# A change to a kernel

A Trainium2 kernel in Tile for eight cores. Each change is traced through the code before it is run; then its result is given, and at the end why.

## The inputs

From the reference program:

~~~python
D_MODEL = 1024
BATCH = 1
SEQ = 1024
DEPTH = 1
D_MIX = D_MODEL
D_ATTN = D_MIX // 2
D_POOL = D_MIX - D_ATTN
N_DIFF_HEADS = 4
DIFF_QK_DIM = D_ATTN // (2 * N_DIFF_HEADS)
DIFF_V_DIM = 2 * DIFF_QK_DIM
POOL_WINDOWS = (2, 4, 8, 16)
N_POOL_GROUPS = len(POOL_WINDOWS)
POOL_GROUP_DIM = D_POOL // N_POOL_GROUPS
D_IN_PROJ = 3 * D_ATTN + D_POOL
N_EXPERTS = 32
TOP_K = 4
D_FF = D_MODEL
SWIGLU_LIMIT = 7.0
SWIGLU_ALPHA = 1.702
Q_BLOCK = 128
MOE_BLOCK = 128
RMS_EPS = 1e-5
kernel_name = "hymba_style_diffattn_pool_moe_block"
_drawn_inputs = setup_float32
def setup_float32(seed: int = 0) -> dict:
    key = jax.random.key(0)
    ks = jax.random.split(key, 24)
    f32 = jnp.float32
    L = DEPTH
    def nrm(k, shape, scale):
        return jax.random.normal(k, shape, f32) * scale
    return {
        "x": nrm(ks[0], (BATCH, SEQ, D_MODEL), 1.0),
        "norm1_g": 1.0 + nrm(ks[1], (L, D_MODEL), 0.02),
        "w_in": nrm(ks[2], (L, D_MODEL, D_IN_PROJ), D_MODEL ** -0.5),
        "lambda_q1": nrm(ks[3], (L, DIFF_QK_DIM), 0.1),
        "lambda_k1": nrm(ks[4], (L, DIFF_QK_DIM), 0.1),
        "lambda_q2": nrm(ks[5], (L, DIFF_QK_DIM), 0.1),
        "lambda_k2": nrm(ks[6], (L, DIFF_QK_DIM), 0.1),
        "subln_g": 1.0 + nrm(ks[7], (L, DIFF_V_DIM), 0.02),
        "w_pool": nrm(ks[8], (L, N_POOL_GROUPS, POOL_GROUP_DIM, POOL_GROUP_DIM), POOL_GROUP_DIM ** -0.5),
        "b_pool": nrm(ks[9], (L, N_POOL_GROUPS, POOL_GROUP_DIM), 0.01),
        "pool_scale": 1.0 + nrm(ks[10], (L, D_POOL), 0.02),
        "w_out": nrm(ks[11], (L, D_MIX, D_MODEL), D_MIX ** -0.5),
        "norm2_g": 1.0 + nrm(ks[12], (L, D_MODEL), 0.02),
        "router_w": nrm(ks[13], (L, D_MODEL, N_EXPERTS), D_MODEL ** -0.5),
        "router_b": nrm(ks[14], (L, N_EXPERTS), 0.01),
        "w_gate": nrm(ks[15], (L, N_EXPERTS, D_MODEL, D_FF), D_MODEL ** -0.5),
        "b_gate": nrm(ks[16], (L, N_EXPERTS, D_FF), 0.01),
        "w_up": nrm(ks[17], (L, N_EXPERTS, D_MODEL, D_FF), D_MODEL ** -0.5),
        "b_up": nrm(ks[18], (L, N_EXPERTS, D_FF), 0.01),
        "w_down": nrm(ks[19], (L, N_EXPERTS, D_FF, D_MODEL), D_FF ** -0.5),
        "b_down": nrm(ks[20], (L, N_EXPERTS, D_MODEL), 0.01),
        "final_g": 1.0 + nrm(ks[21], (D_MODEL,), 0.02),
    }
def setup_float32(seed=0):
    import zlib
    import numpy as np
    out = dict(_drawn_inputs(seed))
    spreads = {}
    factors = {'lambda_q2': 34.365,
     'b_gate': 8.0,
     'b_up': 22.425,
     'b_down': 8.0,
     'final_g': 7.554,
     'b_pool': 2.893}
    for name, (base, spread) in spreads.items():
        noise = np.random.default_rng([zlib.crc32(name.encode()), seed]).standard_normal(out[name].shape)
        drawn = base * np.exp(spread * noise) if base else spread * noise
        out[name] = __import__('jax').numpy.asarray(drawn.astype(out[name].dtype))
    for name, factor in factors.items():
        out[name] = (out[name] * factor).astype(out[name].dtype)
    return out
def setup_inputs():
    return {k: jnp.asarray(v).astype(jnp.bfloat16) for k, v in setup_float32(0).items()}
~~~

## The kernel

This version passes the check below. Parts that the changes do not touch are left out, as marked.

~~~python
import contextlib
import ml_dtypes
import numpy as np
import concourse.bass as bass
from concourse import mybir
from concourse.kernels.custom_comms.operand import get_peer_info
from concourse.libnrt import PhysicalAddress
BF = mybir.dt.bfloat16
F32 = mybir.dt.float32
HF = mybir.dt.float16
I32 = mybir.dt.int32
ALU = mybir.AluOpType
ACTF = mybir.ActivationFunctionType
AX = mybir.AxisListType
GROUPS = [list(range(8))]
ENGS = [mybir.EngineType.PE, mybir.EngineType.DVE, mybir.EngineType.Activation, mybir.EngineType.SP,
        mybir.EngineType.Pool]
CAP = 256
TRASH = 1024
NEG = -1.0e30
def input_shard_spec():
    four = ("core_a", "core_b")
    return {
        "w_pool": (None, four, None, None),
        "b_pool": (None, four, None),
        "pool_scale": (None, four),
    }
C_ME, C_TRI, C_ONE, C_IOTA, C_PB = 0, 128, 256, 384, 640
N_COMMON = C_PB + 8 * 4 * 5
D_MO, D_M, D_OH = 0, 128, 896
D_TIE, D_ID = D_OH + 8, D_OH + 32
N_CORE = D_ID + 18
R_G1, R_G2, R_SG, R_PS, R_BP, R_BG, R_BU = 0, 8, 16, 17, 18, 32, 48
def _tables():
    q = np.arange(128)
    common = np.zeros((128, N_COMMON), np.float32)
# ... lines 37 to 45 left out
    core = np.zeros((8, 128, N_CORE), np.float32)
    for pid in range(8):
# ... lines 48 to 51 left out
        ):
            diff = 2 * (q[None, :] - q[:, None]) + par - kpar + off
            cnt = np.minimum(2 * q + par + 1, w)[None] if first else w
            m = ((diff >= 0) & (diff < w)) / cnt - (diff == 0)
            core[pid, :, D_M + n * 128:D_M + (n + 1) * 128] = m
# ... lines 57 to 61 left out
    bf = ml_dtypes.bfloat16
    return np.eye(128).astype(bf), common.astype(bf), core.astype(bf)
def kernel(tc, ins, outs):
    nc = tc.nc
# ... lines 66 to 70 left out
    hbuf = nc.dram_tensor("hbuf", [1024 + 256, 1024], BF)
    hcopy = nc.dram_tensor("hcopy", [1024, 1024], BF)
    es = contextlib.ExitStack()
    with es:
# ... lines 75 to 79 left out
        def after(inst, first):
            tc.add_manual_dep(inst.ins, first.ins.name,
                              mybir.DependencyInfo(mybir.DependencyClass.Sync, mybir.DependencyReason.DATA),
                              reason="bulk loads stay behind the exchanges")
        rows = pa.tile([128, 128], BF, name="rows")
        nc.vector.memset(rows[:], 0.0)
        nc.sync.dma_start(rows[0:8, :], ins["norm1_g"][0].rearrange("(k p) -> k p", p=128))
        identt = cst.tile([128, 128], BF, name="identt")
        nc.scalar.dma_start(identt[:], t_ident[:, :])
        ident = identt[:]
        identh_ = cst.tile([128, 128], HF, name="identh_")
        nc.vector.tensor_copy(identh_[:], ident)
        identh = identh_[:]
        X = pa.tile([128, 8, 1024], BF, name="X", tag="X")
        W = pa.tile([128, 8, 4, 128], BF, name="W")
# ... lines 95 to 99 left out
        def load_x(e):
            for j in range(4):
                (nc.sync if j % 2 == 0 else nc.scalar).dma_start(X[:, e * 4 + j, :], xv[e, :, j, :])
        def load_wi(f):
            nc.sync.dma_start(W[:, :, f, :], wv[bass.ds(head, 1), :, :, f, :].rearrange("o p k c -> (o p) k c"))
# ... lines 105 to 109 left out
        def row(r, n, src):
            nc.gpsimd.dma_start(rows[r:r + n, :], src)
# ... lines 112 to 115 left out
        brows = pa.tile([128, 2, 128], BF, name="brows")
# ... lines 117 to 120 left out
        core = cst.tile([128, N_CORE], BF, name="core")
        nc.sync.dma_start(core[:], t_core[bass.ds(pid * 128, 128), :])
        common = cst.tile([128, N_COMMON], BF, name="common")
        nc.sync.dma_start(common[:], t_common[:, :])
        ones = common[:, C_ONE:C_ONE + 128]
        lamt = cst.tile([128, 4, 64], BF, name="lamt")
        for n, key in enumerate(("lambda_q1", "lambda_k1", "lambda_q2", "lambda_k2")):
            nc.gpsimd.dma_start(lamt[:, n, :], ins[key][:, :].to_broadcast([128, 64]))
        wpool = cst.tile([128, 128], BF, name="wpool")
        nc.gpsimd.dma_start(wpool[:], ins["w_pool"][0, 0])
        xo = mid.tile([128, 1024], BF, name="xo")
# ... lines 132 to 134 left out
        g2b = mid.tile([128, 1024], BF, name="g2b")
        nc.sync.dma_start(g2b[:], ins["norm2_g"][:, :].to_broadcast([128, 1024]))
        rw = mid.tile([128, 8, 32], BF, name="rw")
        nc.sync.dma_start(rw[:], ins["router_w"][0].rearrange("(k p) e -> p k e", p=128))
        rbb = mid.tile([128, 32], BF, name="rbb")
        nc.sync.dma_start(rbb[:], ins["router_b"][:, :].to_broadcast([128, 32]))
        wout = wp.tile([128, 8, 1024], BF, name="wout", tag="R", bufs=1)
# ... lines 142 to 144 left out
        zero = cst.tile([128, 512], BF, name="zero")
        nc.gpsimd.memset(zero[:], 0.0)
        wts, dyn = {}, {}
        def plan():
            for e in range(4):
# ... lines 150 to 155 left out
                for kind, q in [(kind, q) for q in range(4) for kind in "gu"] + [("d", q) for q in range(4)]:
                    cq = slice(q * 256, q * 256 + 256)
                    if (e, kind) == (1, "d"):
                        whole = whole or wp.tile([128, 8, 1024], BF, name="wd1", tag="R", bufs=1)
                        t = whole[:, :, cq]
                    else:
                        t = wp.tile([128, 8, 256], BF, name=f"w{kind}{e}{q}", tag="w")[:]
                    wts[e, kind, q] = t
                    src = ins[{"g": "w_gate", "u": "w_up", "d": "w_down"}[kind]][0]
                    src = src.rearrange("e (k p) n -> e p k n", p=128)
                    at = pid * 4 + e if e < 2 else dyn[e - 2]
                    yield nc.sync.dma_start(t, src[bass.ds(at, 1), :, :, cq].rearrange("o p k n -> (o p) k n"))
        loader = plan()
        def pieces(n, gate=None):
            for _ in range(n):
                d = next(loader, None)
                if d is not None and gate is not None:
                    after(d, gate)
# ... lines 174 to 176 left out
        def big(shape, dt, name):
            return ps.tile(shape, dt, name=name, tag="big", bufs=2)
        def one(shape, dt, name):
            return ps.tile(shape, dt, name=name, tag="one", bufs=3)
        mhalf = cst.tile([128, 8], F32, name="mhalf")
        nc.gpsimd.memset(mhalf[:], -0.5)
        def rsqrt(dst, src, n, inv, scale=1.0):
            t = cst.tile([128, 8], F32, name="rs_t", bufs=3)
            nc.vector.tensor_scalar(t[:, :n], src, inv * scale, 1e-5 * scale, ALU.mult, ALU.add)
            nc.gpsimd.tensor_tensor(dst, t[:, :n], mhalf[:, :n], ALU.pow)
        gp = one([128, 8], BF, "gp")
        nc.tensor.transpose(gp[:], rows[0:8, :], ident[0:8, 0:8])
        g1 = cst.tile([128, 8], F32, name="g1")
        nc.vector.tensor_scalar(g1[:], gp[:], 1 / 16, None, ALU.mult)
        def junk():
            return pa.tile([128, 1024], BF, name="junk", tag="Em", bufs=4)
        ss = pa.tile([128, 8], F32, name="ss")
        rstd = pa.tile([128, 8], F32, name="rstd")
        hT = pa.tile([128, 2, 8, 512], HF, name="hT")
        for e in range(2):
            for j in range(4):
                n = e * 4 + j
                if j % 2:
                    nc.scalar.activation(junk()[:], X[:, n, :], ACTF.Square, accum_out=ss[:, n:n + 1])
                else:
                    nc.vector.tensor_tensor_reduce(junk()[:], X[:, n, :], X[:, n, :], 1.0, 0.0,
                                                   ALU.mult, ALU.add, ss[:, n:n + 1])
            rsqrt(rstd[:, e * 4:e * 4 + 4], ss[:, e * 4:e * 4 + 4], 4, 1 / 1024, 1 / 256)
            for k2 in range(4):
                tp = one([128, 2, 4, 128], BF, "tp")
                for kk in range(2):
                    k = 2 * k2 + kk
                    for j in range(4):
                        nc.tensor.transpose(tp[:, kk, j, :], X[:, e * 4 + j, k * 128:(k + 1) * 128], ident)
                k = 2 * k2
                nc.scalar.activation(hT[:, e, k, :], tp[:, 0].rearrange("p a b -> p (a b)"), ACTF.Copy,
                                     scale=g1[:, k:k + 1])
                nc.vector.tensor_scalar(hT[:, e, k + 1, :], tp[:, 1].rearrange("p a b -> p (a b)"),
                                        g1[:, k + 1:k + 2], None, ALU.mult)
        KVU = pa.tile([128, 8, 384], HF, name="KVU")
        kT = pa.tile([128, 2, 512], HF, name="kT")
        q0 = pa.tile([128, 512], HF, name="q0")
        q1 = pa.tile([128, 512], HF, name="q1")
        nc.gpsimd.memset(q0[:], 0.0)
        nc.gpsimd.memset(q1[:], 0.0)
        for e in range(2):
# ... lines 223 to 227 left out
            if e:
                for j in range(4):
                    nc.scalar.activation(KVU[:, 4 + j, 0:128], kp[:, j, :], ACTF.Copy, scale=rstd[:, 4 + j:5 + j])
            else:
                nc.vector.tensor_tensor(KVU[:, 0:4, 0:128], kp[:], rstd[:, 0:4].unsqueeze(2).to_broadcast([128, 4, 128]),
                                        ALU.mult)
        qp = one([128, 512], F32, "qp")
        for k in range(8):
            mm = nc.tensor.matmul(qp[:], W[:, k, 0, :], hT[:, bass.ds(par, 1), k, :].rearrange("p o c -> p (o c)"),
                                  start=k == 0, stop=k == 7)
        with tc.issue_after(mm.ins):
            for e in range(2):
                kt = one([128, 4, 128], HF, "kt")
                for j in range(4):
                    nc.tensor.transpose(kt[:, j, :], KVU[:, e * 4 + j, 0:128], identh)
                (nc.scalar.copy if e else nc.vector.tensor_copy)(kT[:, e, :], kt[:].rearrange("p a b -> p (a b)"))
        nc.vector.tensor_copy(q0[0:64, :], qp[0:64, :])
        nc.scalar.copy(q1[64:128, :], qp[64:128, :])
        rq = pa.tile([128, 4], F32, name="rq")
        nc.vector.tensor_scalar(rq[:], rstd[:, bass.ds(par * 4, 4)], 0.125, None, ALU.mult)
        nrq = pa.tile([128, 4], F32, name="nrq")
        nc.vector.tensor_scalar(nrq[:], rq[:], -1.0, None, ALU.mult)
        lt = cst.tile([128, 2, 64], F32, name="lt")
        nc.gpsimd.tensor_tensor(lt[:, 0], lamt[:, 0], lamt[:, 1], ALU.mult)
        nc.gpsimd.tensor_tensor(lt[:, 1], lamt[:, 2], lamt[:, 3], ALU.mult)
        ls = cst.tile([128, 2], F32, name="ls")
        nc.vector.tensor_reduce(ls[:], lt[:], AX.X, ALU.add)
        le = cst.tile([128, 2], F32, name="le")
        nc.scalar.activation(le[:], ls[:], ACTF.Exp)
        nlam = cst.tile([128, 1], F32, name="nlam")
        nc.vector.scalar_tensor_tensor(nlam[:], le[:, 1:2], -0.2, le[:, 0:1], ALU.add, ALU.subtract)
        SA = pa.tile([128, 8, 64], HF, name="SA")
        SP = pa.tile([128, 8, 64], HF, name="SP")
        so = pa.tile([128, 4], F32, name="so")
        ro = pa.tile([128, 4], F32, name="ro")
        def projvu(e):
            for j2 in range(2):
                vp = one([128, 2, 256], F32, "vp")
                for jj in range(2):
                    j = 2 * j2 + jj
                    n = e * 4 + j
                    for k in range(8):
                        nc.tensor.matmul(vp[:, jj, :], hT[:, e, k, j * 128:(j + 1) * 128], W[:, k, 2:4, :],
                                         start=k == 0, stop=k == 7)
                    nc.scalar.activation(KVU[:, n, 128:384], vp[:, jj, :], ACTF.Copy, scale=rstd[:, n:n + 1])
        st = {}
        O = ps.tile([128, 4, 128], F32, name="O")
        def scores(i):
            n = (i + 1) * 128
            qs = slice(i * 128, n)
            mx = pa.tile([128, 2], F32, name="mx", bufs=3)
            nb = pa.tile([128, 2], F32, name="nb", bufs=3)
            sm = pa.tile([128, 2], F32, name="sm", bufs=4)
            r = pa.tile([128, 2], F32, name="r", bufs=4)
            if i < 2:
                both = big([128, 2, 2, 256], F32, "S")
                Ss = [both[:, 0], both[:, 1]]
            else:
                Ss = [big([128, 2, 512], F32, "S")[:] for _ in range(2)]
            Es = []
            for m, qm in enumerate((q0, q1)):
                S = Ss[m]
                for e, mask in enumerate((common[:, C_ME:C_ME + 128], core[:, D_MO:D_MO + 128])):
                    nc.tensor.matmul(S[:, e, 0:n], qm[:, qs], kT[:, e, 0:n], start=True, stop=False)
                    nc.tensor.matmul(S[:, e, qs], ident, mask, start=False, stop=True)
                if i >= 2:
                    nc.vector.tensor_reduce(mx[:, m:m + 1], S[:, :, 0:n], AX.XY, ALU.max)
# ... lines 295 to 298 left out
            for m in range(2):
                Em = pa.tile([128, 2, 512], HF, name="Em", tag="Em", bufs=4)
# ... lines 301 to 304 left out
            rr = pa.tile([128, 1], F32, name="rr", bufs=4)
            nc.vector.scalar_tensor_tensor(rr[:], r[:, 1:2], sm[:, 0:1], nlam[:], ALU.mult, ALU.mult)
            D = pa.tile([128, 128], HF, name="D", bufs=3)
            nc.vector.tensor_scalar(D[:], ident, rr[:], None, ALU.mult)
            st[i] = (Es[0], Es[1], D, r[:, 0:1])
            return ex_
        def av(i):
            n = (i + 1) * 128
            E0, E1, D, r0 = st[i]
            ATs = pa.tile([128, 2, 512], HF, name="ATs", bufs=2)
            for e in range(2):
                AT = one([128, 512], F32, "AT")
                for j in range(i + 1):
                    js = slice(j * 128, (j + 1) * 128)
                    nc.tensor.matmul(AT[:, js], E0[:, e, js], ident, start=True, stop=False)
                    nc.tensor.matmul(AT[:, js], E1[:, e, js], D[:], start=False, stop=True)
                (nc.scalar.copy if e else nc.vector.tensor_copy)(ATs[:, e, 0:n], AT[:, 0:n])
            for e in range(2):
                for j in range(i + 1):
# ... lines 324 to 326 left out
        jo = pa.tile([128, 128], BF, name="jo")
        def subln(lo, hi):
            rsqrt(ro[:, lo:hi], so[:, lo:hi], hi - lo, 1 / 128)
            OT = one([128, 4, 128], HF, "OT")
            for i in range(lo, hi):
                On = pa.tile([128, 128], HF, name="On", bufs=3)
                nc.vector.tensor_scalar(On[:], O[:, i, :], ro[:, i:i + 1], st[i][3], ALU.mult, ALU.mult)
                tr = nc.tensor.transpose(OT[:, i, :], On[:], identh)
            return tr, nc.scalar.mul(SA[:, 2 * lo:2 * hi, :], OT[:, lo:hi, :].rearrange("p i (d c) -> p (i d) c", d=2), sg[:])
        def pooling():
            zp = one([128, 4, 128], F32, "zp")
            for i in range(4):
                mm = [(j, c) for j, c in ((i, 4 if i == 0 else 0), (4 + i, 5 if i == 0 else 1))]
                if i:
                    mm += [(i - 1, 2), (3 + i, 3)]
                for t, (j, c) in enumerate(mm):
                    nc.tensor.matmul(zp[:, i, :], KVU[:, j, 256:384], core[:, D_M + c * 128:D_M + (c + 1) * 128],
                                     start=t == 0, stop=t == len(mm) - 1)
            zs = pa.tile([128, 512], HF, name="zs")
            nc.vector.tensor_copy(zs[:], zp[:].rearrange("p a b -> p (a b)"))
# ... lines 347 to 350 left out
        RB = mid.tile([128, 2, 8, 64], HF, name="RB")
# ... lines 352 to 355 left out
        cp = one([128, 128], BF, "cp")
        nc.tensor.transpose(cp[:], rows[:], ident)
        cols = cst.tile([128, 128], F32, name="cols")
        nc.vector.tensor_copy(cols[:], cp[:])
        bp2 = one([128, 2, 128], BF, "bp2")
        for a in range(2):
            nc.tensor.transpose(bp2[:, a, :], brows[:, a, :], ident)
        cand = cst.tile([128, 2, 128], BF, name="cand")
        nc.scalar.copy(cand[:], bp2[:])
        sg = cst.tile([128, 1], F32, name="sg")
        nc.gpsimd.tensor_scalar_mul(sg[:], cols[:, R_SG:R_SG + 1], 0.8)
        psc = cols[:, R_PS:R_PS + 1]
        pbs = cst.tile([128, 1], F32, name="pbs")
        nc.gpsimd.tensor_tensor(pbs[:], psc, cols[:, R_BP:R_BP + 1], ALU.mult)
        with tc.collective(replica_groups=GROUPS, shared_outs=[RB[:]], sems=2) as cc:
# ... lines 371 to 382 left out
            def pooled(fs):
                for f in fs:
                    for half in range(2):
                        c = f % 4
                        mm = nc.tensor.matmul(op[half][:], RB[:, 1, 2 * c:2 * c + 2, :].rearrange("p r c -> p (r c)"),
                                              wout[:, f, half * 512:half * 512 + 512], start=f == 4, stop=False)
                return mm
            mm = pooled((4, 5, 6))
            with tc.issue_after(mm.ins):
                subln(2, 4)
                tr, sa = subln(0, 2)
            inc_a = cc.remote_dma_broadcast_einops(RB[:, 0], SA[:], remote_sem=cc.sems[1],
                                                   rearrange="R p S c -> S p R c")
            with tc.issue_after(tr.ins):
                pooled((7,))
            cc.wait_inc(cc.sems[1], inc_a, acquire=[RB[:, 0]])
        pieces(5, sa)
        identf = cst.tile([128, 128], F32, name="identf")
        nc.gpsimd.tensor_copy(identf[:], ident)
        rwg = mid.tile([128, 8, 32], F32, name="rwg")
        nc.gpsimd.tensor_tensor(rwg[:], rw[:], cols[:, R_G2:R_G2 + 8].unsqueeze(2).to_broadcast([128, 8, 32]), ALU.mult)
        x1 = mid.tile([128, 1024], F32, name="x1")
        s2 = mid.tile([128, 2], F32, name="s2")
        xx = pa.tile([128, 2, 1024], F32, name="xx", tag="X")
# ... lines 407 to 416 left out
        t2 = mid.tile([128, 1], F32, name="t2")
        nc.vector.tensor_scalar(t2[:], s2[:, 0:1], s2[:, 1:2], 1e-5, ALU.add, ALU.add)
        r2 = mid.tile([128, 1], F32, name="r2")
        nc.gpsimd.tensor_tensor(r2[:], t2[:], mhalf[:, 0:1], ALU.pow)
        for half in range(2):
            hs = slice(half * 512, half * 512 + 512)
            with tc.issue_after(xadd.ins):
                nc.vector.tensor_tensor(xg1[:, hs], x1[:, hs], g2b[:, hs], ALU.mult)
            xt = one([128, 4, 128], F32, "xt")
            for k in range(4):
                nc.tensor.transpose(xt[:, k, :], x1[:, half * 512 + k * 128:half * 512 + (k + 1) * 128], identf[:])
            nc.scalar.copy(x1T[:, half * 4:half * 4 + 4, :], xt[:])
        h2 = mid.tile([128, 1024], BF, name="h2")
        nc.vector.tensor_scalar(h2[:, 0:512], xg1[:, 0:512], r2[:], None, ALU.mult)
        nc.scalar.activation(h2[:, 512:1024], xg1[:, 512:1024], ACTF.Copy, scale=r2[:])
        Gall = mid.tile([128, 8, 32], F32, name="Gall")
        with tc.collective(replica_groups=GROUPS, shared_outs=[hbuf[0:1024, :], Gall[:]], sems=2) as cc:
# ... lines 434 to 438 left out
            lg = mid.tile([128, 32], F32, name="lg")
            nc.vector.scalar_tensor_tensor(lg[:], lp[:], r2[:], rbb[:], ALU.mult, ALU.add)
            v8 = mid.tile([128, 8], F32, name="v8")
            nc.vector.max(v8[:], lg[:])
            nv = mid.tile([128, 1], F32, name="nv")
            nc.vector.tensor_scalar(nv[:], v8[:, 0:1], -1.0, None, ALU.mult)
            ex = mid.tile([128, 32], F32, name="ex")
            exi = nc.scalar.activation(ex[:], lg[:], ACTF.Exp, bias=nv[:])
            nc.vector.tensor_copy(v8[:, 4:8], v8[:, 0:1].to_broadcast([128, 4]))
            rest = mid.tile([128, 32], F32, name="rest")
            nc.vector.match_replace(rest[:], v8[:], lg[:], -3.0e38)
            G = mid.tile([128, 32], F32, name="G")
            nc.vector.tensor_tensor(G[:], rest[:], lg[:], ALU.not_equal)
            er = mid.tile([128, 1], F32, name="er")
            nc.vector.tensor_tensor_reduce(ex[:], G[:], ex[:], 1.0, 0.0, ALU.mult, ALU.add, er[:])
            nc.vector.reciprocal(er[:], er[:])
            nc.vector.tensor_scalar(G[:], ex[:], er[:], None, ALU.mult)
            with tc.issue_after(exi.ins):
                nc.scalar.activation(nv[:], nv[:], ACTF.Silu)
            inc_g = cc.remote_dma_broadcast_einops(Gall[:], G[:], remote_sem=cc.sems[1],
# ... lines 459 to 467 left out
        Gl = mo.tile([128, 8, 4], F32, name="Gl")
        got = nc.vector.tensor_copy(Gl[:, :, 0:2], Gall[:, :, bass.ds(pid * 4, 2)])
        pieces(2, got)
        fgb = mo.tile([128, 1024], BF, name="fgb")
        nc.sync.dma_start(fgb[:], ins["final_g"][:].unsqueeze(0).to_broadcast([128, 1024]))
        bdn = mo.tile([128, 1024], BF, name="bdn")
        nc.gpsimd.memset(bdn[:], 0.0)
        nc.sync.dma_start(bdn[0:32, :], ins["b_down"][0])
        mask = mo.tile([128, 8, 4], BF, name="mask")
        maskall = mo.tile([128, 8, 32], BF, name="maskall")
        R5 = mo.tile([128, 8, 4, 5], BF, name="R5")
        nc.gpsimd.tensor_copy(R5[:].rearrange("p a b c -> p (a b c)"), common[:, C_PB:C_PB + 160])
        posm = mo.tile([128, 4, 8], F32, name="posm")
        left = mo.tile([128, 4], I32, name="left")
        words = mo.tile([128, 2], I32, name="words")
        cts = mo.tile([128, 4], F32, name="cts")
        def tables(lo, after=None):
            sl = slice(lo, lo + 2)
            nc.vector.tensor_scalar(mask[:, :, sl], Gl[:, :, sl], 0.0, None, ALU.is_gt)
            pp = pm.tile([128, 8, 2], F32, name="pp", tag="s", bufs=1)
            with tc.issue_after(after.ins) if after is not None else contextlib.ExitStack():
                nc.tensor.matmul(pp[:], common[:, C_TRI:C_TRI + 128], mask[:, :, sl], start=True, stop=False)
            for b in range(7):
                nc.tensor.matmul(pp[:, b + 1:8, :], ones, mask[:, b:b + 1, sl].to_broadcast([128, 7 - b, 2]),
# ... lines 492 to 496 left out
        def width_word(lo, flag):
            wf = mo.tile([128, 2], F32, name="wf", bufs=2)
            nc.vector.tensor_scalar(wf[:], cts[:, lo:lo + 2], 32.0, float(CAP), ALU.max, ALU.min)
            wd = mo.tile([128, 1], F32, name="wd", bufs=2)
            nc.vector.scalar_tensor_tensor(wd[:], wf[:, 1:2], 256.0, wf[:, 0:1], ALU.mult, ALU.add)
            if flag is None:
                return nc.vector.tensor_scalar(words[:, lo // 2:lo // 2 + 1], wd[:], -257.0, None, ALU.add)
            else:
                return nc.vector.scalar_tensor_tensor(words[:, lo // 2:lo // 2 + 1], wd[:], -257.0, flag, ALU.add, ALU.add)
        tables(0)
        iota = common[:, C_IOTA:C_IOTA + CAP]
        toff = mo.tile([128, 2], F32, name="toff")
        nc.gpsimd.iota(toff[:], [[128, 2]], base=TRASH, channel_multiplier=1, allow_small_or_imprecise_dtypes=True)
        idxs, gsl, xgs = {}, {}, {}
        def pick(pos, lo=0, hi=8, Sel=None, neg=None):
            if Sel is None:
                Sel = mo.tile([128, 8, CAP], BF, name="Sel", bufs=2)
            for b in range(lo, hi):
                if neg is not None and b > 6:
                    nc.scalar.activation(Sel[:, b, :], iota, ACTF.Square, bias=neg[:, b:b + 1])
                    nc.scalar.activation(Sel[:, b, :], Sel[:, b, :], ACTF.Relu, scale=-1.0, bias=1.0)
                else:
                    nc.vector.tensor_scalar(Sel[:, b, :], iota, pos[:, b:b + 1], None, ALU.is_equal)
            return Sel
        def select(Sel, r5, src, after=None):
            lp2 = pm.tile([128, 2, 5], F32, name="lp2", tag="s", bufs=1)
            ls2 = mo.tile([128, 2, 5], F32, name="ls2", bufs=5)
            ig = mo.tile([128, 2], I32, name="ig", bufs=5)
            xg = []
            for t in range(2):
                for b in range(8):
                    with tc.issue_after(after.ins) if after is not None else contextlib.ExitStack():
                        pe = nc.tensor.matmul(lp2[:, t, :], Sel[:, b, t * 128:(t + 1) * 128], r5[:, b, :],
                                              start=b == 0, stop=b == 7)
            nc.vector.tensor_copy(ls2[:], lp2[:])
            igs = nc.vector.scalar_tensor_tensor(ig[:], ls2[:, :, 1], 128.0, ls2[:, :, 0], ALU.mult, ALU.add)
            for t in range(2):
                g = mo.tile([128, 1024], BF, name="xg", bufs=8)
                last = nc.gpsimd.indirect_dma_start(
                    g[:], None, src[:, :], bass.IndirectOffsetOnAxis(ap=ig[:, t:t + 1], axis=0))
                xg.append(g)
            tv = mo.tile([128, 2], F32, name="tv", bufs=5)
            nc.vector.tensor_scalar(tv[:], ls2[:, :, 2], -1.0, 1.0, ALU.mult, ALU.add)
            isx = mo.tile([128, 2], I32, name="isx", bufs=5)
            nc.vector.tensor_tensor(tv[:], tv[:], toff[:], ALU.mult)
            dv = nc.vector.tensor_tensor(isx[:], tv[:], ig[:], ALU.add)
            gs = mo.tile([128, 2], F32, name="gs", bufs=5)
            nc.vector.tensor_tensor(gs[:], ls2[:, :, 3], ls2[:, :, 4], ALU.add)
            nc.vector.tensor_scalar(gs[:], gs[:], 1 / 1.702, None, ALU.mult)
            return xg, isx, gs, last, pe, dv, igs
        def lists(e, Sel=None, after=None):
            Sel = Sel if Sel is not None else pick(posm[:, e, :])
            xgs[e], idxs[e], gsl[e], last, pe, dv, igs = select(Sel, R5[:, :, e, :], hbuf, after)
            return last, pe, dv, igs
        def xpose(xg):
            xT = mo.tile([128, 8, CAP], BF, name="xT", bufs=2)
            for t in range(2):
                tp = pm.tile([128, 8, 128], BF, name="tpx", tag="tp", bufs=2)
                for k in range(8):
                    mm = nc.tensor.transpose(tp[:, k, :], xg[t][:, k * 128:(k + 1) * 128], ident)
                nc.scalar.copy(xT[:, 0:4, t * 128:(t + 1) * 128], tp[:, 0:4])
                ev = nc.vector.tensor_copy(xT[:, 4:8, t * 128:(t + 1) * 128], tp[:, 4:8])
            return xT, mm, ev
        work = []
        for w in range(2):
            work.append([mo.tile([128, CAP], F32 if c == "g" else BF, name=f"work{w}{c}") for c in "gsu"])
            for t in work[-1][1:]:
                nc.gpsimd.memset(t[:], 0.0)
        b7 = mo.tile([128, 1], F32, name="b7")
        nc.gpsimd.memset(b7[:], 7 * 1.702)
        yTs = [mo.tile([128, 8, CAP], BF, name=f"yTs{w}") for w in range(2)]
        for t in yTs:
            nc.gpsimd.memset(t[:], 0.0)
        npos = mo.tile([128, 8], F32, name="npos")
        nc.vector.tensor_scalar(npos[:], posm[:, 0, :], -1.0, None, ALU.mult)
        last, pe, dv, igs = lists(0, pick(posm[:, 0, :], neg=npos))
        pieces(4, last)
        shapes = []
        def widths(n):
            engs = (nc.tensor, nc.vector, nc.scalar)
            word = nc.values_load(words[0:1, n:n + 1], engines=ENGS if n == 0 else ENGS[:3], min_val=0, max_val=(1 << 17) - 1)
            for i in range(2):
                shapes.append([eng.shape_register(2 * n + i) for eng in engs])
            for j, eng in enumerate(engs):
                eng.move_shape([shapes[2 * n][j], shapes[2 * n + 1][j]], [[(1, (word & 255) + 1)], [(1, ((word >> 8) & 255) + 1)]])
            return word
        with tc.issue_after(igs.ins):
            nc.vector.tensor_scalar(maskall[:], Gall[:], 0.0, None, ALU.is_gt)
            ct = pm.tile([128, 32], F32, name="ct", tag="y", bufs=2)
            for b in range(8):
                pe = nc.tensor.matmul(ct[:], ones, maskall[:, b, :], start=b == 0, stop=b == 7)
            cnt = mo.tile([128, 8, 4], F32, name="cnt")
            ctc = nc.vector.tensor_copy(cnt[:].rearrange("p c s -> p (c s)"), ct[:])
            own = core[:, D_OH:D_OH + 8]
            oh8 = mo.tile([128, 2, 8], F32, name="oh8")
            nc.vector.tensor_tensor(oh8[:], cnt[:, :, 0:2].rearrange("p c s -> p s c"),
                                    own.unsqueeze(1).to_broadcast([128, 2, 8]), ALU.mult)
            nc.vector.tensor_reduce(cts[:, 0:2], oh8[:], AX.X, ALU.add)
            flag = mo.tile([128, 1], F32, name="flag")
            nc.vector.tensor_reduce(flag[:], cnt[:].rearrange("p c s -> p (c s)"), AX.X, ALU.max)
            nc.vector.tensor_scalar(flag[:], flag[:], float(CAP), 65536.0, ALU.is_gt, ALU.mult)
            wop = width_word(0, flag[:])
        wm = pm.tile([128, 512], F32, name="wm", tag="gu", bufs=3)
        with tc.issue_after(pe.ins):
            for n in range(5):
                wmm = nc.tensor.matmul(wm[:], ident, common[:, 0:512], start=n == 0, stop=n == 4)
        with tc.issue_after(wmm.ins):
            word0 = widths(0)
        pieces(26 - 9 - 3 - 5 - 2 - 4, last)
        xT, mm, ev = xpose(xgs[0])
        with tc.issue_after(igs.ins):
            Sel1 = pick(posm[:, 1, :], 0, 3)
        with tc.issue_after(wop.ins):
            Sel1 = pick(posm[:, 1, :], 3, 8, Sel1)
        last, pe, dv, _ = lists(1, Sel1, mm)
        V = nc.vector
        bgs = mo.tile([128, 2, 2, 8], F32, name="bgs")
        bgd = mo.tile([128, 2, 2, 8], F32, name="bgd")
        own_b = cols[:, R_BG:R_BG + 32].rearrange("p (a s f) -> p a s f", a=2, s=2)
        nc.gpsimd.tensor_scalar(bgs[:, 0], own_b[:, 0], -1.0, 7.0, ALU.mult, ALU.add)
        nc.gpsimd.tensor_scalar_add(bgs[:, 1], own_b[:, 1], 1.0)
        def hidden(aT, f, wg, wu, xT, b_g, b_u, sr):
            gu = pm.tile([128, 2, CAP], F32, name="gu", tag="gu", bufs=3)
            for a, wt in enumerate((wg, wu)):
                for k in (4, 5, 6, 7, 0, 1, 2, 3):
                    hmm = nc.tensor.matmul(gu[:, a, :].shape_from_register(sr[0]), wt[:, k, :],
                                     xT[:, k, :].shape_from_register(sr[0]), start=k == 4, stop=k == 3)
            gm, sl, um = work[f % 2]
            nc.scalar.activation(gm[:].shape_from_register(sr[2]), gu[:, 0, :].shape_from_register(sr[2]), ACTF.Relu,
                                 scale=-1.0, bias=b_g)
            hact = nc.scalar.activation(sl[:].shape_from_register(sr[2]), gm[:].shape_from_register(sr[2]), ACTF.Silu,
                                 scale=-1.702, bias=b7[:])
            nc.vector.tensor_scalar(um[:].shape_from_register(sr[1]), gu[:, 1, :].shape_from_register(sr[1]),
                                    b_u, 8.0, ALU.add, ALU.min)
            return nc.vector.scalar_tensor_tensor(aT[:, f, :], um[:], -6.0, sl[:], ALU.max, ALU.mult), hmm, hact
        def down(yT, ds, wd, aT, sr):
            yps = [pm.tile([128, CAP], F32, name="yp", tag="y", bufs=2) for _ in ds]
            for fs in (range(7), (7,)) if len(ds) > 1 else (range(8),):
                for d, yp in zip(ds, yps):
                    for f in fs:
                        dmm = nc.tensor.matmul(yp[:].shape_from_register(sr[0]), wd(d)[:, f, :],
                                         aT[:, f, :].shape_from_register(sr[0]), start=f == 0, stop=f == 7)
            for d, yp in zip(ds, yps):
                leave(yT, d, yp, sr)
            return dmm
        def leave(yT, d, yp, sr):
            if d % 2:
                nc.vector.tensor_scalar(yT[:, d, :].shape_from_register(sr[1]), yp[:].shape_from_register(sr[1]),
                                        1.0, None, ALU.mult)
            else:
                nc.scalar.activation(yT[:, d, :].shape_from_register(sr[2]), yp[:].shape_from_register(sr[2]),
                                     ACTF.Copy)
        def put(yT, lo, hi, t, gs, rowv, ix):
            tp = pm.tile([128, hi - lo, 128], BF, name="tpy", tag="tp", bufs=2)
            for d in range(lo, hi):
                nc.tensor.transpose(tp[:, d - lo, :], yT[:, d, t * 128:(t + 1) * 128], ident)
            yb = mo.tile([128, (hi - lo) * 128], BF, name="yb", tag="yb", bufs=4)
            nc.vector.tensor_scalar(yb[:], tp[:].rearrange("p a b -> p (a b)"), gs[:, t:t + 1], None, ALU.mult)
            return nc.gpsimd.indirect_dma_start(
                rowv, bass.IndirectOffsetOnAxis(ap=ix[:, t:t + 1], axis=0), yb[:], None, compute_op=ALU.add)
        def overflow():
            def tiles(n, shape):
                return [wp.tile(shape, BF, name="ov", tag="w") for _ in range(n)]
# ... lines 660 to 674 left out
                        def load(key, t):
                            src = ins[key][0].rearrange("e (k p) n -> e p k n", p=128)
                            for q in range(4):
                                nc.sync.dma_start(t[q][:], src[bass.ds(ex, 1), :, :, q * 256:q * 256 + 256]
                                                  .rearrange("o p k n -> (o p) k n"))
# ... lines 680 to 694 left out
        def more(slot, first, n, H, A, wg, wu, Sel, xTo, aTo, load):
            def bank():
                return pm.tile([128, 512], F32, name="ob", tag="gu", bufs=3)
            load("w_gate", wg)
            load("w_up", wu)
            pos = mo.tile([128, 8], F32, name="pos", bufs=2)
            V.tensor_scalar(pos[:], posm[:, slot, :], float(-first), None, ALU.add)
            gsc = mo.tile([128, 8], F32, name="gsc", bufs=2)
# ... lines 703 to 715 left out
            for f in range(8):
# ... lines 717 to 721 left out
                t1 = mo.tile([128, 1024], BF, name="t1", tag="xg", bufs=8)
                t2_ = mo.tile([128, 1024], BF, name="t2_", tag="xg", bufs=8)
                t3_ = mo.tile([128, 512], F32, name="t3_", tag="xg", bufs=8)
# ... lines 725 to 730 left out
            for t in range(n // 128):
                tp = pm.tile([128, 8, 128], BF, name="tps", tag="tp", bufs=2)
                for b in range(8):
                    nc.tensor.transpose(tp[:, b, :], Sel[b // 4][:, b % 4, t * 128:t * 128 + 128], ident)
                V.tensor_copy(xTo[t // 2][:, t % 2 * 2:t % 2 * 2 + 2, :].rearrange("p a c -> p (a c)"),
                              tp[:].rearrange("p a b -> p (a b)"))
            Y = [t[:].rearrange("p a c -> p (a c)").rearrange("p (t n) -> p t n", t=2) for t in Sel]
            for t in range(n // 128):
# ... lines 739 to 754 left out
        def assign():
            tie = core[:, D_TIE:D_TIE + 16]
            Dk = mo.tile([128, 16], F32, name="Dk")
            V.tensor_tensor(Dk[:].rearrange("p (c s) -> p c s", s=2), cnt[:, :, 2:4],
                            tie.rearrange("p (c s) -> p c s", s=2), ALU.add)
            cmpd = mo.tile([128, 16, 16], F32, name="cmpd", tag="bsel", bufs=2)
            V.tensor_tensor(cmpd[:], Dk[:].unsqueeze(1).to_broadcast([128, 16, 16]),
                            Dk[:].unsqueeze(2).to_broadcast([128, 16, 16]), ALU.is_gt)
            rD = mo.tile([128, 16], F32, name="rD")
            V.tensor_reduce(rD[:], cmpd[:], AX.X, ALU.add)
            L = mo.tile([128, 8], F32, name="L")
            V.tensor_tensor(L[:], cnt[:, :, 0], cnt[:, :, 1], ALU.add)
            V.tensor_tensor(L[:], L[:], core[:, D_TIE + 16:D_TIE + 24], ALU.add)
            cmpl = mo.tile([128, 8, 8], F32, name="cmpl")
            rL = mo.tile([128, 8], F32, name="rL")
            ro8 = mo.tile([128, 8], F32, name="ro8")
            r_own = mo.tile([128, 2], F32, name="r_own")
            oh = mo.tile([128, 2, 16], F32, name="oh")
            for n in range(2):
# ... lines 774 to 779 left out
                if n == 0:
                    pick = mo.tile([128, 8, 16], F32, name="pick")
# ... lines 782 to 784 left out
                    pl = mo.tile([128, 8], F32, name="pl")
                    V.tensor_reduce(pl[:], pick[:], AX.X, ALU.add)
                    V.tensor_tensor(L[:], L[:], pl[:], ALU.add)
            eo = mo.tile([128, 2, 16], F32, name="eo")
            eid = mo.tile([128, 4], I32, name="eid")
            V.tensor_tensor(eo[:], oh[:], core[:, D_ID:D_ID + 16].unsqueeze(1).to_broadcast([128, 2, 16]), ALU.mult)
            eidf = mo.tile([128, 2], F32, name="eidf")
            V.tensor_reduce(eidf[:], eo[:], AX.X, ALU.add)
            V.tensor_copy(eid[:, 2:4], eidf[:])
            gsel = mo.tile([128, 8, 16], F32, name="gsel", bufs=2)
# ... lines 795 to 800 left out
            ce = mo.tile([128, 2, 16], F32, name="ce")
# ... lines 802 to 811 left out
            bsel = [mo.tile([128, 2, 8, 16], F32, name="bsel", tag="bsel", bufs=2) for _ in range(2)]
# ... lines 813 to 820 left out
        def puts(e, part, parts):
            nd = 8 // parts
            prev = None
            for t in range(2):
                rowv = hbuf[:, :] if parts == 1 else hbuf[:, :].rearrange("r (h c) -> (r h) c", h=2)
                sc = put(yTs[e % 2], part * nd, part * nd + nd, t, gsl[e], rowv, idxs[e] if parts == 1 else idx2[part])
                scat.setdefault((e, part), []).append(sc)
                if t:
                    tc.declare_no_dep(sc.ins, prev.ins, query=mybir.DependencyQuery.ANY, reason="disjoint rows")
                prev = sc
                if part:
                    for o in scat[e, 0]:
                        tc.declare_no_dep(sc.ins, o.ins, query=mybir.DependencyQuery.ANY, reason="disjoint columns")
        for e in range(4):
            sr = shapes[e]
            aT = mo.tile([128, 8, CAP], BF, name="aT", bufs=2)
            for f in range(8):
                fs = slice(f % 2 * 128, f % 2 * 128 + 128)
                if (e, f) == (0, 2):
                    with tc.issue_after(ev.ins):
                        eid, bsel = assign()
                if (e, f) == (0, 4):
                    tables(2, hmm)
                    Sel2 = pick(posm[:, 2, :], 0, 3)
                if (e, f) in ((0, 5), (0, 6)):
                    with tc.issue_after(hids[-2].ins):
                        Sel2 = pick(posm[:, 2, :], f * 3 - 12, min(f * 3 - 9, 8), Sel2)
                if (e, f) == (0, 7):
                    with tc.issue_after(hids[-1].ins):
                        Sel3 = pick(posm[:, 3, :], 0, 2)
                if (e, f) == (1, 2):
                    for n in range(2):
                        with tc.issue_after(hid.ins):
                            V.tensor_reduce(bgd[:, :, n, :], bsel[n][:], AX.X, ALU.add)
                    V.tensor_scalar(bgd[:, 0], bgd[:, 0], -1.0, 7.0, ALU.mult, ALU.add)
                    V.tensor_scalar(bgd[:, 1], bgd[:, 1], 1.0, None, ALU.add)
                if (e, f) == (1, 4):
                    with tc.issue_after(hid.ins), tc.issue_after(hmm.ins), tc.issue_after(hact.ins):
                        widths(1)
                hid, hmm, hact = hidden(aT, f, wts[e, "g", f // 2][:, :, fs], wts[e, "u", f // 2][:, :, fs], xT,
                       (bgs, bgd)[e // 2][:, 0, e % 2, f:f + 1], (bgs, bgd)[e // 2][:, 1, e % 2, f:f + 1], sr)
                hids.append(hid)
                if f % 2:
                    if (e, f) == (0, 7):
                        pieces(4)
                    elif e:
                        pieces(2)
            nxt = xpose(xgs[e + 1])[0] if e < 3 else None
            if e == 0:
                with tc.issue_after(hids[-1].ins):
                    Sel3 = pick(posm[:, 3, :], 2, 8, Sel3)
            yT = yTs[e % 2]
            parts = 2 if e == 3 else 1
            for part in range(parts):
                nd = 8 // parts
                for d in range(part * nd, part * nd + nd):
                    if d != 1:
                        dmm = down(yT, (0, 1) if d == 0 else (d,),
                             lambda d: wts[e, "d", d // 2][:, :, d % 2 * 128:d % 2 * 128 + 128], aT, sr)
                    if (e, d) == (0, 1):
                        lists(2, Sel2, dmm)
                    if (e, d) == (0, 3):
                        last, _, _, _ = lists(3, Sel3, dmm)
                        pieces(8, last)
                        for side in range(2):
                            t2_ = mo.tile([128, 2], I32, name=f"idx2{side}")
# ... lines 887 to 891 left out
            if e == 0:
                Gb = mid.tile([128, 128], BF, name="Gb")
                nc.gpsimd.memset(Gb[:], 0.0)
                nc.gpsimd.tensor_copy(Gb[:, 0:32], G[:])
                gT = pm.tile([128, 128], BF, name="gT", tag="tp", bufs=2)
                nc.tensor.transpose(gT[:], Gb[:], ident)
                gTs = mid.tile([128, 128], BF, name="gTs")
                nc.scalar.copy(gTs[:], gT[:])
                for half in range(2):
                    hs = slice(half * 512, half * 512 + 512)
                    bp = pm.tile([128, 512], F32, name="bp", tag="y", bufs=2)
                    nc.tensor.matmul(bp[:], gTs[:], bdn[:, hs], start=True, stop=True)
                    nc.vector.tensor_tensor(x1[:, hs], x1[:, hs], bp[:], ALU.add)
            xT = nxt
        fin = es.enter_context(tc.sbuf_pool(name="fin", bufs=1))
        RY = wp.tile([128, 8, 1024], BF, name="RY", tag="R", bufs=1)
        with tc.collective(replica_groups=GROUPS, shared_outs=[RY[:]], sems=2) as cc:
            incs = []
            with tc.issue_after(scat[3, 1][1].ins):
                mark = nc.gpsimd.memset(flag[:], 0.0)
            for h in range(2):
                with tc.issue_after(mark.ins):
                    incs.append(cc.remote_dma_broadcast_einops(
                        RY[:, :, h * 512:h * 512 + 512], hbuf[0:1024, h * 512:h * 512 + 512],
                        remote_sem=cc.sems[h], rearrange="R (S p) n -> S p R n"))
                if h == 0:
                    send = nc.cur_bb.bb.instructions[-1]
                    for o in scat[3, 1]:
                        tc.declare_no_dep(send, o.ins, query=mybir.DependencyQuery.ANY, reason="disjoint columns")
            for h in range(2):
                cc.wait_inc(cc.sems[h], incs[h], acquire=[RY[:, :, h * 512:h * 512 + 512]])
        overflow()
        m8 = lamt[:, 0:2].rearrange("p a c -> p (a c)")
        nc.gpsimd.tensor_scalar(m8, ident, -8.0, None, ALU.mult)
        xh = mo.tile([128, 1024], BF, name="xh", tag="xg", bufs=8)
        xl = mo.tile([128, 1024], BF, name="xl", tag="xg", bufs=8)
        ob = mo.tile([128, 1024], BF, name="ob", tag="xg", bufs=8)
        XF = wp.tile([128, 1024], F32, name="XF", tag="w")
        OA = [wp.tile([128, 8, 256], BF, name=f"OA{c}", tag="w") for c in range(4)]
        s3 = fin.tile([128, 4], F32, name="s3")
        nc.scalar.copy(xh[:], x1[:])
        nc.vector.tensor_tensor(xl[:], x1[:], xh[:], ALU.subtract)
        sps = []
        for c in range(4):
            cs = slice(c * 256, c * 256 + 256)
            sp = pm.tile([128, 256], F32, name="sp", tag="y" if c < 2 else "gu", bufs=2 if c < 2 else 3)
            sps.append(sp)
            nc.tensor.matmul(sp[:], ident, xh[:, cs], start=True, stop=False)
            nc.tensor.matmul(sp[:], ident, xl[:, cs], start=False, stop=False)
            nc.tensor.matmul(sp[:], m8, h2[:, cs], start=False, stop=False)
        for c in range(4):
            cs = slice(c * 256, c * 256 + 256)
            sp = sps[c][:]
            for r in range(8):
                nc.tensor.matmul(sp, ident, RY[:, r, cs], start=False, stop=r == 7)
            nc.scalar.activation(xo[:, cs], sp, ACTF.Square, scale=1 / 32, accum_out=s3[:, c:c + 1])
            nc.vector.tensor_tensor(XF[:, cs], sp, fgb[:, cs], ALU.mult)
        t3 = fin.tile([128, 2], F32, name="t3")
        r3 = fin.tile([128, 1], F32, name="r3")
# ... lines 951 to 953 left out
        for c in range(4):
            cs = slice(c * 256, c * 256 + 256)
            if c % 2:
                nc.vector.tensor_scalar(ob[:, cs], XF[:, cs], r3[:], None, ALU.mult)
            else:
                nc.scalar.activation(ob[:, cs], XF[:, cs], ACTF.Copy, scale=r3[:])
        ov = out[0].rearrange("(d s two) n -> two s d n", two=2, d=8)
        with tc.collective(replica_groups=GROUPS, shared_outs=[o[:] for o in OA], sems=4) as cc:
            for arm in tc.SwitchCoreId([mybir.EngineType.Pool, mybir.EngineType.SP], n=128):
                base = arm.logical - arm.logical % 8
                chip = {pa.to_logical() - base: pa
# ... lines 965 to 971 left out
                for c in range(4):
                    cs = slice(c * 256, c * 256 + 256)
                    if rank == 0:
                        cc.wait_inc(cc.sems[c], sum(p.peer_dma_mask.bit_count() for p in peers), acquire=[OA[c][:]])
                        for h in range(2):
                            nc.sync.dma_start(ov[h][:, 1:8, cs], OA[c][h * 64:h * 64 + 64, 1:8, :])
                    else:
                        peer = peers[rank - 1]
                        cc.remote_dma(OA[c][:, rank, :], ob[:, cs], remote_sem=cc.sems[c], pid=peer.peer_pid,
                                      routing_id=peer.peer_routing_id, dma_engine_mask=peer.peer_dma_mask)
~~~

## The check

Each version is built for the chip and then run in the instruction-level simulator with its race detector on. The run must end, and the outputs must be finite and agree with the reference within bounds. A version can fail by a data race, a semaphore race, a deadlock, NaN or inf, wrong values, a read of memory that it has not written, or a refusal by the build. The simulator fills memory that was never written with NaN and refuses most reads of bytes that still belong to an earlier tile. Tile gives a tile its slot at its first write; tiles of one tag take their slots in the order in which the code first writes them, while other ready work may be reordered; a deadlock over slots is found when the kernel is built. The race detector takes semaphore waits and drains, with what follows from them, as order. Queue order serves between TensorE's matmuls and transposes, except in the row-tile case below; on another engine it does not order a compute instruction's write after an earlier compute instruction's read, whatever the distance. It also counts as data races, when nothing orders them, two engines on one PSUM bank and 32-partition quadrant, reads included; two matmuls from different row tiles of one tiling mode into one bank and quadrant; and two Pool instructions in which different Q7 cores both read or both write the same 16 partitions, the cores being counted from each operand's start partition. A wait on an engine's compute instruction covers its earlier compute instructions. Most reads of SBUF or PSUM bytes last written under another tensor's name are refused, padding included.

## Change 1, to the kernel above

~~~diff
--- before.py
+++ after.py
@@ -554,8 +554,9 @@
                 tp = pm.tile([128, 8, 128], BF, name="tpx", tag="tp", bufs=2)
                 for k in range(8):
                     mm = nc.tensor.transpose(tp[:, k, :], xg[t][:, k * 128:(k + 1) * 128], ident)
-                nc.scalar.copy(xT[:, 0:4, t * 128:(t + 1) * 128], tp[:, 0:4])
+                ea = nc.scalar.copy(xT[:, 0:4, t * 128:(t + 1) * 128], tp[:, 0:4])
                 ev = nc.vector.tensor_copy(xT[:, 4:8, t * 128:(t + 1) * 128], tp[:, 4:8])
+                tc.declare_no_dep(ev.ins, ea.ins, query=mybir.DependencyQuery.ANY, reason="disjoint columns")
             return xT, mm, ev
         work = []
         for w in range(2):
@@ -602,8 +603,14 @@
                 wmm = nc.tensor.matmul(wm[:], ident, common[:, 0:512], start=n == 0, stop=n == 4)
         with tc.issue_after(wmm.ins):
             word0 = widths(0)
+            for n in range(3):
+                wmm = nc.tensor.matmul(wm[:], ident, common[:, 0:512], start=n == 0, stop=n == 2)
         pieces(26 - 9 - 3 - 5 - 2 - 4, last)
-        xT, mm, ev = xpose(xgs[0])
+        with tc.issue_after(wmm.ins):
+            xT, mm, ev = xpose(xgs[0])
+        with tc.issue_after(mm.ins):
+            for n in range(2):
+                mm = nc.tensor.matmul(wm[:], ident, common[:, 0:512], start=n == 0, stop=n == 1)
         with tc.issue_after(igs.ins):
             Sel1 = pick(posm[:, 1, :], 0, 3)
         with tc.issue_after(wop.ins):
~~~

### Trace

1. The hunks, in order.
   - Hunk 1, `xpose`: the ScalarE copy is named `ea`, and `tc.declare_no_dep(ev.ins, ea.ins, query=mybir.DependencyQuery.ANY, ...)` is added for each `t`. It touches PSUM tag `tp` (bufs=2) and SBUF tile `xT`.
   - Hunk 2a: three more matmuls into `wm` (PSUM tag `gu`, bufs=3) after `widths(0)`, with `wmm` rebound.
   - Hunk 2b: `xpose(xgs[0])` is traced under `issue_after(wmm.ins)`.
   - Hunk 2c: two more matmuls into `wm` behind the last transpose, with `mm` rebound. `mm` goes on to `lists(1, Sel1, mm)`.

2. Hunk 2a: are the operands legal and written? The stationary `ident` is 128x128 bf16, and the moving `common[:, 0:512]` is 128x512 bf16, both loaded by DMA much earlier. The output `wm` is 128 x 512 fp32 = 2048 bytes, one bank. The passing loop `for n in range(5)` has the same operands. The new loop gives `start` at n=0 and `stop` at n=2, so the group is complete. No printed line reads `wm`, so its overwritten values reach nothing.

3. Hunks 2a and 2c: can the longer life of `wm` deadlock tag `gu`? The order of first writes is `wm`, then `gu` for (0,0), (0,1), (0,2). The first two take the free slots, and the third needs a released one, such as that of `wm`. The last accessor of `wm` is now the n=1 matmul of hunk 2c. It needs the transposes of `xpose(xgs[0])`, which need `xgs[0]` and two `tp` slots. None of these needs a `gu` tile, and the code writes all of them before `hidden`. No cycle forms.

4. Hunk 2b: does `issue_after(wmm.ins)` bend anything around `xpose`? It adds NoSync edges on TensorE only, so the 16 transposes queue behind the filler matmuls. `wmm` needs `ident`, `common` and, through the block, the earlier filler matmuls. Those follow `pe`, a count matmul over `maskall`. None of that waits on `xT`, so this ordering is acyclic.

5. Hunk 2c: the rebound `mm` is a TensorE instruction, as before. In `select`, `issue_after(after.ins)` places the `lp2` matmuls behind it. `lp2` has tag `s`, bufs=1, and its previous tile is drained by `nc.vector.tensor_copy(ls2[:], lp2[:])` of `lists(0)`. That needs nothing from the fillers. Closed.

6. Hunk 1, the SBUF side: do the two copies share bytes of `xT`? For t=0, `ea` writes `xT[:, 0:4, 0:128]` and `ev` writes `xT[:, 4:8, 0:128]`. For t=1 the columns are 128:256. All are disjoint, so the stated reason holds for SBUF. The matmuls of `hidden` keep their own dependencies on both writers.

7. Hunk 1, the PSUM side: does "disjoint columns" also hold for the sources? `tp` is [128, 8, 128] bf16: 8 x 128 x 2 = 2048 bytes per partition, exactly one bank. `ea` reads `tp[:, 0:4]`, bytes 0 to 1023, and `ev` reads `tp[:, 4:8]`, bytes 1024 to 2047, of the same bank, on all four quadrants. The Trainium skill's PSUM page states that two engines on one bank and quadrant collide even when both only read and even at disjoint columns. The check counts that as a data race.

8. Does something else still order `ea` and `ev`? In `before.py` the dependency between the two engines on one bank did it, and the added line removes exactly that pair. The later-then-earlier argument order is the one `puts` uses. For t=0 of `xpose(xgs[0])`, `ea` waits for transposes k=0..3 and `ev` for k=4..7, both on TensorE. Neither writes anything the other reads. Between the two lines no instruction is traced, and VectorE and ScalarE have separate queues.

9. Could another path carry the order? `Sel1 = pick(..., 0, 3)` and its successors run on VectorE with no input from `ea`, as `neg` is None there. For t=1, `tp` is in the other slot, and its `ea` and `ev` again wait only on TensorE. A ScalarE wait covering `ev` could come from ScalarE reading something VectorE made after it, but `ea` reads only `tp`. For e=1..3, the transposes wait for both readers of the old slot, which orders different tiles but not the pair. So four calls with two tiles each leave eight unordered pairs. Other fault kinds do not arise: the values copied are unchanged, and no semaphore is touched by hand.

10. Weighing: the fillers are harmless, their slots and operands closing in steps 2 to 5. The `declare_no_dep` leaves ScalarE and VectorE reading one bank with no wait between them, first in `xpose(xgs[0])` at t=0. This holds on any schedule the printed lines allow, unless an incidental wait happens to order the pair. The forecast is a data race through a PSUM bank conflict.

Verdict before the run: it fails with a data race (chance of passing: 5 in 100).

### Result

The version failed with a data race.

~~~text
concourse.bass_interp.WorkerRaceCondition: Worker process crashed during simulation: 1 (exit code 1), 2 (exit code 1), 3 (exit code 1), 4 (exit code 1), 6 (exit code 1), 7 (exit code 1), 8 (exit code 1)
Worker 1 raised bass_rust.PsumBankConflict: PSUM bank conflict (core 0): Activation READ(tpx_1059) and the earlier DVE READ(tpx_1059) both use PSUM bank 6, partitions 0-31, and nothing orders them: the earlier instruction is DVE instruction #118 and engine Activation is only synchronized with DVE instructions through #112. Two engines may not access one 2048-byte PSUM bank within the same 32-partition quadrant at the same time, reads included and whether or not their bytes overlap (here partitions 0-127 on DVE and 0-127 on Activation): the bank is one single-ported RAM per partition and the ha [cut]
Prior Instruction I-1069 : DVE TensorCopy wait:S[PE_88]>=403 out=[dt.bfloat16@xT_1058_set+1024:[[2048, 128], [256, 4], [1, 128]]] in=[dt.bfloat16@tpx_1059_set+512:[[1024, 128], [1, 512]]]  update:S[DVE_88]++1 layer=timed_kernel
Current Instruction I-1068 : ACT TensorCopy wait:S[PE_88]>=403 out=[dt.bfloat16@xT_1058_set:[[2048, 128], [256, 4], [1, 128]]] in=[dt.bfloat16@tpx_1059_set:[[1024, 128], [1, 512]]]  update:S[Activation_88]++1 layer=timed_kernel
Prior Instruction Traceback:
File "kernel.py", line 610, in kernel
xT, mm, ev = xpose(xgs[0])
File "kernel.py", line 558, in xpose
ev = nc.vector.tensor_copy(xT[:, 4:8, t * 128:(t + 1) * 128], tp[:, 4:8])
~~~

## Trying a fix

Steps 7 to 9 already found this fault. The message's tile `tpx_1059` in bank 6 is the `tp` of `xpose(xgs[0])`: the ScalarE copy `ea` (I-1068) and the VectorE copy `ev` (I-1069) both wait only for PE at 403, and the added `tc.declare_no_dep` removed their order.

~~~diff
--- before.py
+++ after.py
@@ -555,7 +555,6 @@
                 for k in range(8):
                     mm = nc.tensor.transpose(tp[:, k, :], xg[t][:, k * 128:(k + 1) * 128], ident)
-                ea = nc.scalar.copy(xT[:, 0:4, t * 128:(t + 1) * 128], tp[:, 0:4])
+                nc.scalar.copy(xT[:, 0:4, t * 128:(t + 1) * 128], tp[:, 0:4])
                 ev = nc.vector.tensor_copy(xT[:, 4:8, t * 128:(t + 1) * 128], tp[:, 4:8])
-                tc.declare_no_dep(ev.ins, ea.ins, query=mybir.DependencyQuery.ANY, reason="disjoint columns")
             return xT, mm, ev
         work = []
~~~

Without the `tc.declare_no_dep` line the second copy of each `tp` tile waits for the first again, in all four calls of `xpose`, as in the passing kernel. The filler matmuls into `wm` stay. The remaining risk is theirs: a cycle through `issue_after` or tag `gu`. The failing version was built and reached the simulator with them, their operands are written, and nothing printed reads `wm`, so that risk is small. Chance of passing: 94 in 100.

The patched version passed the check.

The run confirms that with the `tc.declare_no_dep` line gone nothing else fails (the patched version was not run on a chip). The patch cures the fault in all four calls: the two copies of one `tp` tile are ordered again. It gives up the overlap of those copies, which is all of hunk 1. The filler matmuls stay; they passed together and no run tested them alone.

## Why change 1 failed

The rule that decides the case is in the check's text, and the Trainium skill's PSUM page measures it: a ScalarE read with a VectorE read on one bank and quadrant raises `PSUM_COLLISION`, and colliding readers mostly get wrong data. A chip run in which the two reads overlap would be harmed (not run). In the passing kernel, the dependency that Tile draws between two engines on one bank ordered the same two copies.

The trace in hindsight. Steps 7 and 8 decided it. One sentence of step 8 is false: "`ea` waits for transposes k=0..3 and `ev` for k=4..7". Both copies wait for the same count, `S[PE_88]>=403`, so `ea` also waits for the transposes that `ev` needs; this still leaves the two copies unordered. One sentence of step 9 is also too wide: "the transposes wait for both readers of the old slot". Tag `tp` holds `gT` as well, written after `xpose(xgs[1])` and before `xpose(xgs[2])`, and its only reader is the ScalarE copy into `gTs`; this does not order the pair either. Step 8's reading of the argument order is settled as well, since the declaration did take effect.

Step 3 holds: "The last accessor of `wm` is now the n=1 matmul of hunk 2c" fits the code. Recounted, 4 calls times 2 tiles gives the eight pairs of step 9; the run names one pair, the others were not reported. The closing of the filler matmuls in steps 2 to 5 is supported by the patched version, which keeps them and passes.

To carry over. When a change declares no dependency between accesses of two engines because their columns are disjoint, compute whether both operands touch one 2 KiB PSUM bank and quadrant; there reads conflict too, whatever the columns, unless something else orders the two accesses.
